# A change to a kernel

A Trainium2 kernel in Tile. Each change is traced through the code before it is run; then its result is given, and at the end why.

## The inputs

From the reference program:

~~~python
D_MODEL = 1024
BATCH = 1
SEQ = 512
DEPTH = 2
HEAD_DIM = 64
ATT_HEADS = (3 * D_MODEL) // (8 * HEAD_DIM)
ATT_KV_HEADS = ATT_HEADS // 3
ATT_WIDTH = ATT_HEADS * HEAD_DIM
ATT_KV_WIDTH = ATT_KV_HEADS * HEAD_DIM
WINDOW = 128
BLOCK = 128
ROPE_DIM = HEAD_DIM // 4
ROPE_THETA = 500000.0
DN_HEADS = (3 * D_MODEL) // (8 * HEAD_DIM)
DN_WIDTH = DN_HEADS * HEAD_DIM
DN_CONV = 5
DN_CHUNK = 64
RW_HEADS = (D_MODEL - ATT_WIDTH - DN_WIDTH) // HEAD_DIM
RW_WIDTH = RW_HEADS * HEAD_DIM
W_RANK = 64
A_RANK = 64
G_RANK = 128
RW_IN = 3 * RW_WIDTH + W_RANK + A_RANK + G_RANK
D_FF = (11 * D_MODEL) // 4
FFN_CONV = 3
NORM_EPS = 1e-6
RW_LN_EPS = 64e-5
IN_SPLITS = (ATT_WIDTH, ATT_KV_WIDTH, ATT_KV_WIDTH, 3 * DN_WIDTH, DN_WIDTH,
             2 * DN_HEADS, 2 * DN_HEADS, RW_IN)
N_IN = sum(IN_SPLITS)
kernel_name = 'hybrid_parallel_head_encoder'
~~~

The reference program's inputs, by name, type and shape:

~~~text
x: float32 [1, 512, 1024]
positions: int32 [1, 512]
norm_mix: float32 [2, 1024]
w_in: float32 [2, 1024, 3224]
attn_sink: float32 [2, 6]
dn_conv: float32 [2, 5, 1152]
dn_a_log: float32 [2, 2, 6]
dn_dt_bias: float32 [2, 2, 6]
dn_norm: float32 [2, 64]
rw_mu: float32 [2, 2, 1024]
rw_w0: float32 [2, 2, 256]
rw_w_up: float32 [2, 2, 64, 256]
rw_a0: float32 [2, 2, 256]
rw_a_up: float32 [2, 2, 64, 256]
rw_g_up: float32 [2, 128, 256]
rw_k_k: float32 [2, 256]
rw_k_a: float32 [2, 256]
rw_r_k: float32 [2, 4, 64]
rw_ln_w: float32 [2, 256]
rw_ln_b: float32 [2, 256]
w_out: float32 [2, 1024, 1024]
norm_ffn: float32 [2, 1024]
ffn_w_up: float32 [2, 1024, 5632]
ffn_conv: float32 [2, 3, 5632]
ffn_w_down: float32 [2, 2816, 1024]
norm_final: float32 [1024]
~~~

## The kernel

This version passes the check below. Parts that the changes do not touch are left out, as marked.

~~~python
import math
from contextlib import ExitStack
import numpy as np
import concourse.bass as bass
from concourse import mybir
F32 = mybir.dt.float32
F32R = mybir.dt.float32r
I32 = mybir.dt.int32
AF = mybir.ActivationFunctionType
ALU = mybir.AluOpType
AX = mybir.AxisListType
P = 128
T = 512
D = 1024
KT = 8
DEPTH = 2
NCH = 8
CL = 64
D_FF = 2816
NFT = D_FF // P
NPAIR_DN = 3
NPAIR_RW = 2
EPS = 1e-6
RW_EPS = 64e-5
DEC = math.exp(-0.5)
NEG = -1e30
COL_Q, COL_K, COL_V = 0, 384, 512
COL_DQKV, COL_Z, COL_AB, COL_RW = 640, 1792, 2176, 2200
CONSTS = {}
def _const_array():
    cols = []
    def add(name, a):
        a = np.asarray(a, np.float32)
        full = np.zeros((P, a.shape[1]), np.float32)
        full[: a.shape[0]] = a
        at = sum(c.shape[1] for c in cols)
        CONSTS[name] = (at, a.shape[1])
        cols.append(full)
    i = np.arange(P)
    add("ones", np.ones((P, P)))
# ... lines 41 to 47 left out
    for name, v in (("eps", EPS), ("rweps", RW_EPS), ("one", 1.0), ("halfpi", math.pi / 2)):
        add(name, np.full((P, 1), v))
    add("ident", np.eye(P))
    add("bd1", (i[:, None] // 64 == i[None, :] // 64))
    rot = np.zeros((P, P))
# ... lines 53 to 57 left out
    kk = np.arange(384)
    add("attm", np.where(np.abs(kk[None, :] - 128 - i[:, None]) <= 128, 0.0, NEG))
    s, t = (i % 64)[:, None], np.arange(64)[None, :]
    add("mb", -np.concatenate([s < t, s <= t], 1).astype(np.float32))
# ... lines 62 to 75 left out
_CONST = _const_array()
PARAM_ROWS = [("norm_mix", 8), ("norm_ffn", 8), ("rw_mu", 16), ("rw_w0", 4), ("rw_a0", 4), ("rw_k_k", 2), ("rw_k_a", 2), ("rw_r_k", 2),
              ("rw_ln_w", 2), ("rw_ln_b", 2), ("dn_norm", 1), ("dn_dt_bias", 1), ("dn_a_log", 1), ("norm_final", 8), ("dn_conv", 45), ("ffn_conv", 132)]
PARAM_AT = {name: sum(k for _, k in PARAM_ROWS[:i]) for i, (name, _) in enumerate(PARAM_ROWS)}
NPAR = sum(k for _, k in PARAM_ROWS)
def _param_array(inputs):
    layers = []
    for l in range(DEPTH):
        parts = []
        for name, k in PARAM_ROWS:
            a = np.asarray(inputs[name], np.float32)
            a = a if name == "norm_final" else a[l]
            if name == "dn_norm":
                a = np.concatenate([a, a])
            elif name in ("dn_dt_bias", "dn_a_log"):
                a = np.concatenate([a.reshape(-1), np.zeros(P - a.size, np.float32)])
            parts.append(a.reshape(k, P))
        layers.append(np.concatenate(parts).T)
    return np.ascontiguousarray(np.stack(layers, 1))
def trunk(tc, t, out):
    nc = tc.nc
    V, S, G, PE = nc.vector, nc.scalar, nc.gpsimd, nc.tensor
    mult, add, sub, mx, mn = ALU.mult, ALU.add, ALU.subtract, ALU.max, ALU.min
    ctx = ExitStack()
    cp = ctx.enter_context(tc.tile_pool(name="cp", bufs=1))
    bp = ctx.enter_context(tc.tile_pool(name="bp", bufs=1))
    psp = ctx.enter_context(tc.tile_pool(name="psp", bufs=8, space=bass.MemoryType.PSUM))
    dp = ctx.enter_context(tc.tile_pool(name="dp", bufs=1, space=bass.MemoryType.DRAM))
    uid = [0]
    def nm(s):
        uid[0] += 1
        return f"{s}{uid[0]}"
    PS_BUFS = {"j": 2, "r": 3, "d": 2, "o": 1}
    T_BUFS = {"r": 6, "d": 4}
    def ps(stream, shape=(P, T)):
        return psp.tile(list(shape), F32, tag="ps" + stream, bufs=PS_BUFS[stream], name=nm("ps"))
    def p4(*free, dt=F32):
        return bp.tile([P, *free], dt, tag="p4", bufs=19, name=nm("p4"))
    def t2(stream, *free, dt=F32):
        return bp.tile([P, *(free or (T,))], dt, tag="t" + stream, bufs=T_BUFS[stream], name=nm("t" + stream))
    def cv(*free, dt=F32):
        return bp.tile([P, *(free or (T,))], dt, tag="cv", bufs=9, name=nm("cv"))
    def at_(*free, dt=F32):
        return bp.tile([P, *(free or (T,))], dt, tag="at", bufs=6, name=nm("at"))
    x4 = p4
    def sm(*free):
        return bp.tile([P, *free], F32, tag="sm", bufs=7, name=nm("sm"))
    def tiny(*free, tag="tiny"):
        return bp.tile([P, *free], F32, tag=tag, bufs=1 if len(free) > 1 else 3, name=nm(tag))
    cst = cp.tile([P, _CONST.shape[1]], F32, name="cst")
    par = cp.tile([P, DEPTH, NPAR], F32, name="par")
    n0, n1 = CONSTS["ident"][0], PARAM_AT["dn_conv"]
    nc.sync.dma_start(par[:, :, :n1], t["params"][:, :, :n1])
    def C(name):
        a, n = CONSTS[name]
        return cst[:, a : a + n]
    ident, bd1, ones = C("ident"), C("bd1"), C("ones")
    at = PARAM_AT
    fconv = [par[:, l, at["ffn_conv"] :] for l in range(DEPTH)]
    par_all, par = par, [par[:, l, :] for l in range(DEPTH)]
    xk = t["xt"]
    def new_x():
        a = [x4(2, T) for _ in range(4)]
        return [a[k // 2][:, k % 2, :] for k in range(KT)]
    x0 = new_x()
    ahead = []
    for k in range(KT):
# ... lines 143 to 145 left out
        if k == 3 or k == KT - 1:
            raw = bp.tile([P, 4, P], F32, tag="wr", bufs=3, name=nm("wr"))
            nc.sync.dma_start(raw, t["w_in"][0].rearrange("(k p) m -> p k m", p=P)[:, k - 3 : k + 1, COL_RW : COL_RW + P])
            ahead.append(raw)
    cols, abias, acoef = [], [], []
    sinkb = [cp.tile([P, 6], F32, name=nm("sink")) for _ in range(DEPTH)]
    def late_params():
        nc.sync.dma_start(cst[:, n0:], t["consts"][:, n0:])
        nc.sync.dma_start(par_all[:, :, n1:], t["params"][:, :, n1:])
        for l in range(DEPTH):
            nc.sync.dma_start(sinkb[l], t["attn_sink"][l].unsqueeze(0).broadcast_to([P, 6]))
    def derive_params():
        for l in range(DEPTH):
            pt = par[l]
            pc = lambda name, n: pt[:, at[name] : at[name] + n]
            dv = cp.tile([P, 24], F32, name=nm("dv"))
            V.tensor_tensor(dv[:, 0:8], pt[:, at["rw_mu"] : at["rw_mu"] + 8], pt[:, at["rw_mu"] + 8 : at["rw_mu"] + 16], add)
            V.tensor_scalar(dv[:, 0:8], dv[:, 0:8], -1.0, 1.0, mult, add)
            V.tensor_scalar(dv[:, 8:10], pc("rw_k_k", 2), -1.0, None, mult)
            V.tensor_scalar(dv[:, 10:12], pc("rw_k_a", 2), -1.0, 1.0, mult, add)
            V.tensor_scalar(dv[:, 12:16], pc("rw_w0", 4), -1.0, None, mult)
            V.tensor_scalar(dv[:, 16:20], pc("rw_a0", 4), -1.0, None, mult)
            cols.append(dv)
            S.activation(dv[:, 20:21], pc("dn_a_log", 1), AF.Exp)
            V.tensor_scalar(dv[:, 20:21], dv[:, 20:21], -1.0, None, mult)
            abias.append(pc("dn_dt_bias", 1)[:24])
            acoef.append(dv[:24, 20:21])
    def exp_ln_tables():
        tc.keep_in_program_order(S.preload_act_table_set("natural_log_exp_and_others"))
    exp_ln_tables()
    cos_t = cp.tile([P, T], F32, name="cos_t")
    sin_t = cp.tile([P, T], F32, name="sin_t")
    def rotary_tables():
        pi_ = t2("d", T, dt=I32)
        nc.sync.dma_start(pi_, t["positions"].broadcast_to([P, T]))
        ang, nr, rr = t2("d"), t2("d"), t2("d")
        V.tensor_copy(ang, pi_)
        V.tensor_scalar(ang, ang, C("freq"), None, mult)
        MAGIC = 1.5 * 2.0**23
        V.tensor_scalar(nr, ang, 1.0 / (2 * math.pi), MAGIC, mult, add)
        V.tensor_scalar(nr, nr, MAGIC, None, sub)
        c1 = 6.28125
        c2 = float(np.float32(2 * math.pi - c1))
# ... lines 189 to 192 left out
        V.scalar_tensor_tensor(rr, nr, -c3, rr, mult, add)
        V.tensor_scalar(rr, rr, 3.14159, -3.14159, mn, mx)
        S.activation(sin_t, rr, AF.Sin)
        V.scalar_tensor_tensor(nr, rr, -1.0, rr, mult, mx)
        S.activation(cos_t, nr, AF.Sin, bias=C("halfpi"), scale=-1.0)
        exp_ln_tables()
    xdram = dp.tile([P, KT, T], F32, name="xd")
    def split(src, gcol, tag, k):
        hi = bp.tile([P, T], F32R, tag=f"hh{k}", bufs=1, name=nm("hh"))
        lo = bp.tile([P, T], F32R, tag=f"hl{k}", bufs=1, name=nm("hl"))
        if gcol is None:
            S.activation(hi, src, AF.Copy)
            V.tensor_tensor(lo, src, hi.bitcast(F32), sub)
        else:
            S.activation(hi, src, AF.Copy, scale=gcol)
            V.scalar_tensor_tensor(lo, src, gcol, hi.bitcast(F32), mult, sub)
        return hi, lo
    class Norm:
        def __init__(self, gcols):
            self.g, self.parts, self.acc, self.sums = gcols, [None] * KT, None, None
            self.rb = bp.tile([P, T], F32, tag="rb", bufs=1, name=nm("rb"))
# ... lines 214 to 235 left out
    WK = 4
    def weights(pieces, nk, m=P):
        parts = []
        for k0 in range(0, nk, WK):
            k1 = min(nk, k0 + WK)
            n = k1 - k0
            if ahead:
                raw = ahead.pop(0)
            else:
                raw = bp.tile([P, WK, m], F32, tag="wr", bufs=3, name=nm("wr"))
                for dst, src in pieces(raw[:, :n, :], k0, k1):
                    nc.sync.dma_start(dst, src)
            hi = bp.tile([P, WK, m], F32R, tag="wh", bufs=3, name=nm("wh"))
            lo = bp.tile([P, WK, m], F32R, tag="wl", bufs=3, name=nm("wl"))
            S.activation(hi[:, :n, :], raw[:, :n, :], AF.Copy)
            G.tensor_tensor(lo[:, :n, :], raw[:, :n, :], hi[:, :n, :].bitcast(F32), sub)
            parts += [(hi[:, k, :], lo[:, k, :]) for k in range(n)]
        return parts
    def product(o, w, x):
        n = len(w)
        for k in range(n):
            (wh, wl), (xh, xl) = w[k], x[k]
            PE.matmul(o, wh, xh, start=k == 0, stop=False)
            PE.matmul(o, wh, xl, start=False, stop=False)
            PE.matmul(o, wl, xh, start=False, stop=k == n - 1)
    def proj(l, parts, c0, m=P, heads=None):
        w = t["w_in"][l].rearrange("(k p) m -> p k m", p=P)
        def pieces(raw, k0, k1):
            if heads is None:
                return [(raw, w[:, k0:k1, c0 : c0 + m])]
            return [(raw[:, :, 64 * i : 64 * i + 64], w[:, k0:k1, c0 + 64 * h : c0 + 64 * h + 64]) for i, h in enumerate(heads)]
        o = ps("j")
        product(o[:m, :], weights(pieces, KT, m), parts)
        return o
    def sigmoid(dst, src, bias=0.0, scale=1.0):
        S.activation(dst, src, AF.Exp, bias=bias, scale=-scale)
        sigmoid_tail(dst)
    def sigmoid_tail(dst):
        S.activation(dst, dst, AF.Ln, bias=C("one")[: dst.shape[0]])
        S.activation(dst, dst, AF.Exp, scale=-1.0)
    def rsqrt(dst, src, eps, scale=1.0):
        S.activation(dst, src, AF.Ln, bias=C(eps), scale=scale)
        S.activation(dst, dst, AF.Exp, scale=-0.5)
    def chunk_sums(dst, src, backward):
        q0 = src.base_partition()
        m = C("smask")[q0 : q0 + src.shape[0]]
        if backward:
            dst, src = dst[:, ::-1], src[:, ::-1]
        V.tensor_tensor_scan(dst, m, src, 0.0, mult, add)
    def tok_major(st, src, evac):
        pk = ps(st)
        for j in range(4):
            PE.transpose(pk[:, P * j : P * j + P], src[:, P * j : P * j + P], ident)
        v = pk.rearrange("p (j h d) -> p j h d", h=2, d=CL)
        for e in range(2):
            for h in range(2):
                evac(slice(64 * h, 64 * h + 64), slice(e, NCH, 2), v[64 * e : 64 * e + 64, :, h, :])
    def c8(a):
        return a.rearrange("p (c t) -> p c t", t=CL)
    def run(g):
        while True:
            try:
                next(g)
            except StopIteration as e:
                return e.value
    def invert(dpk, upper, E, work):
        L = p4(32, 32)
        if upper:
            V.transpose(L, dpk.rearrange("q p t -> q t p"))
        else:
            V.transpose(L.rearrange("p s t -> p t s"), dpk.rearrange("q p t -> q t p"))
        yield
        for j in range(1, 31):
            r = 31 - j
            tmp = work[:, : r * j].rearrange("p (r j) -> p r j", j=j)
            E.tensor_tensor(tmp, L[:, j + 1 : 32, j : j + 1].broadcast_to([P, r, j]), L[:, j : j + 1, 0:j].broadcast_to([P, r, j]), mult)
            E.tensor_tensor(L[:, j + 1 : 32, 0:j], L[:, j + 1 : 32, 0:j], tmp, add)
            yield
        Lf = L.rearrange("p a b -> p (a b)")
        G.memset(Lf[:, 0:1024:33], 1.0)
        o1, o2 = p4(32, 32), p4(32, 32)
        nat, swp = L, L.rearrange("p a b -> p b a")
        V.transpose(o1.rearrange("q p c -> q c p"), nat if upper else swp)
        V.transpose(o2.rearrange("q p c -> q c p"), swp if upper else nat)
        return o1, o2
    def finish_inverse(st, o1, o2, units, upper, sign):
        ra, rb = (0, 32) if upper else (32, 0)
        n = len(units)
        for g0 in range(0, n, 16):
            grp = units[g0 : g0 + 16]
            py = ps(st)
            yt = t2(st, 16, 32)
            for i, (p, mt, c) in enumerate(grp):
                for h in (0, 64):
                    PE.matmul(py[h + rb : h + rb + 32, 32 * i : 32 * i + 32], mt[h + ra : h + ra + 32, c, rb : rb + 32], o2[h + ra : h + ra + 32, p, :], start=True, stop=True)
            for h in (0, 64):
                S.activation(yt[h + rb : h + rb + 32, : len(grp), :], py[h + rb : h + rb + 32, : 32 * len(grp)].rearrange("q (p c) -> q p c", c=32), AF.Copy)
            pw = ps(st)
            for i, (p, mt, c) in enumerate(grp):
                for h in (0, 64):
                    PE.matmul(pw[h + ra : h + ra + 32, 32 * i : 32 * i + 32], yt[h + rb : h + rb + 32, i, :], o1[h + rb : h + rb + 32, p, :], start=True, stop=True)
            for i in range(0, len(grp), 8):
                mt = grp[i][1]
                for h in (0, 64):
                    S.activation(mt[h + ra : h + ra + 32, :, rb : rb + 32], pw[h + ra : h + ra + 32, 32 * i : 32 * i + 256].rearrange("q (p c) -> q p c", c=32), AF.Copy, scale=sign)
        for i in range(0, n, 8):
            p, mt, _ = units[i]
            for h in range(0, P, 32):
                S.activation(mt[h : h + 32, :, h % 64 : h % 64 + 32], o1[h : h + 32, p : p + 8, :], AF.Copy)
    def token_shift(l, o, i, rb, dst):
        u = t2("r")
        V.tensor_tensor(u, o, rb, mult)
        S.activation(dst, u, AF.Copy, scale=cols[l][:, i : i + 1])
        mu = at["rw_mu"]
        V.scalar_tensor_tensor(dst[:, 1:], u[:, :-1], par[l][:, mu + i : mu + i + 1], dst[:, 1:], mult, add)
        V.scalar_tensor_tensor(dst[:, :-1], u[:, 1:], par[l][:, mu + 8 + i : mu + 9 + i], dst[:, :-1], mult, add)
    def rwkv_prep(l, pr_, st, wau):
        pt, dv = par[l], cols[l]
# ... lines 354 to 366 left out
        pp, ip = p4(2, T), sw
        S.activation(pp, sw, AF.Exp, scale=-DEC)
        S.activation(ip, sw, AF.Exp, scale=DEC)
        kcol = pt[:, at["rw_k_k"] + pr_ : at["rw_k_k"] + pr_ + 1]
        sq = t2("r")
        S.activation(sq, k, AF.Square, scale=kcol)
        pn = ps("r")
        PE.matmul(pn, bd1, sq, start=True, stop=True)
# ... lines 375 to 381 left out
        PE.matmul(pb, bd1, rk, start=True, stop=True)
# ... lines 383 to 385 left out
        nb, kt = p4(2, T), p4(2, T)
# ... lines 387 to 397 left out
        vt = cv(NCH, CL)
# ... lines 399 to 428 left out
        for d in range(2):
# ... lines 430 to 432 left out
            tk = t2("r", NCH, CL)
            tok_major("r", kt[:, d, :], lambda ph, cs, a: S.activation(tk[ph, cs, :], a, AF.Copy))
            pu, pk = ps("r", (P, NCH, CL)), ps("r", (P, NCH, CL))
            for c in range(NCH):
                for h in (0, 64):
                    hs = slice(h, h + 64)
                    PE.matmul(pu[hs, step(c, d), :], gks[d][hs, c, 0:64], vt[hs, c, :], start=True, stop=True)
                    PE.matmul(pk[hs, step(c, d), :], tk[hs, c, :], vt[hs, c, :], start=True, stop=True)
            S.activation(uv[:, d], pu, AF.Copy)
            V.tensor_tensor(kv[:, d], pk, pcs[:, pr_, d, :].unsqueeze(2).broadcast_to([P, NCH, CL]), mult)
        py = ps("r")
        for c in range(NCH):
            for h in (0, 64):
                hs = slice(h, h + 64)
                PE.matmul(py[hs, CL * c : CL * c + CL], vt[hs, c, :], gks[0][hs, c, 64:128], start=True, stop=False)
                PE.matmul(py[hs, CL * c : CL * c + CL], vt[hs, c, :], gks[1][hs, c, 127:63:-1], start=False, stop=True)
        S.activation(st["y"][:, pr_, :], py, AF.Copy)
        st["ar"] += ars
        st["gb"] += gbs
        st["tb"].append(tb)
        st["uv"].append(uv)
        st["kv"].append(kv)
    def gram(dst, lhs, ar, mask):
        for c0 in range(0, NCH, 4):
            pg = ps("r")
            for c in range(c0, c0 + 4):
                for h in (0, 64):
                    PE.matmul(pg[h : h + 64, P * (c - c0) : P * (c - c0) + P], lhs[h : h + 64, CL * c : CL * c + CL], ar[h : h + 64, c, :], start=True, stop=True)
            V.tensor_tensor(dst[:, c0 : c0 + 4, :], pg.rearrange("p (c t) -> p c t", t=P), C(mask).unsqueeze(1).broadcast_to([P, 4, P]), mult)
    def both(a, step):
        c = min(step, NCH - 1 - step)
        return a[:, :, c : NCH - c : NCH - 1 - 2 * c, :], step >= NCH // 2
    def rwkv_scan(st):
        ar, gb, tb, uv, kv, pcs = st["ar"], st["gb"], st["tb"], st["uv"], st["kv"], st["pc"]
        y = st["y"].rearrange("p a (c t) -> p a c t", t=CL)
        units = [(u, u // 2, u % 2, slice(h, h + 64)) for u in range(4) for h in (0, 64)]
        state = rest = None
        for step in range(NCH):
            ch = [step, NCH - 1 - step]
            if state is not None:
                pt1 = ps("r", (P, 4, CL))
                for u, p, d, hs in units:
                    PE.matmul(pt1[hs, u, :], ar[u][hs, ch[d], 0:64], state[hs, u, :], start=True, stop=True)
                t1 = sm(4, CL)
                for p in range(2):
                    V.tensor_tensor(t1[:, 2 * p : 2 * p + 2, :], pt1[:, 2 * p : 2 * p + 2, :], uv[p][:, :, step, :], add)
                rest(0)
            psa = ps("r", (P, 4, CL))
            for u, p, d, hs in units:
                PE.matmul(psa[hs, u, :], gb[u][hs, ch[d], 0:64], uv[p][hs, d, step, :] if state is None else t1[hs, u, :], start=True, stop=True)
            sa = sm(4, CL)
            V.tensor_copy(sa, psa)
            old = state
            rt = [slice(64, 128), slice(127, 63, -1)]
            if old is not None:
                rest(1)
            if step < NCH - 1:
                if old is not None:
                    xs = sm(4, CL)
                    G.tensor_tensor(xs, old, pcs[:, :, :, step : step + 1].rearrange("p a d o -> p (a d) o").broadcast_to([P, 4, CL]), mult)
                    for p in range(2):
                        G.tensor_tensor(xs[:, 2 * p : 2 * p + 2, :], xs[:, 2 * p : 2 * p + 2, :], kv[p][:, :, step, :], add)
                pst = ps("r", (P, 4, CL))
                for u, p, d, hs in units:
                    PE.matmul(pst[hs, u, :], tb[p][hs, d, ch[d], :], sa[hs, u, :], start=True, stop=True)
                state = sm(4, CL)
                if old is not None:
                    V.tensor_tensor(state, pst, xs, add)
                else:
                    for p in range(2):
                        V.tensor_tensor(state[:, 2 * p : 2 * p + 2, :], pst[:, 2 * p : 2 * p + 2, :], kv[p][:, :, step, :], add)
            def rest(half, step=step, ch=ch, sa=sa, old=old, py=[]):
                if half == 0:
                    py.append(ps("o", (P, 2, 2, CL)))
                py = py[0]
                for u, p, d, hs in units[4 * half : 4 * half + 4]:
                    if old is not None:
                        PE.matmul(py[hs, p, d, :], old[hs, u, :], ar[u][hs, ch[d], rt[d]], start=True, stop=False)
                    PE.matmul(py[hs, p, d, :], sa[hs, u, :], gb[u][hs, ch[d], rt[d]], start=old is None, stop=True)
                if half == 0:
                    return
                dst, rev = both(y, step)
                V.tensor_tensor(dst, py[:, :, ::-1, :] if rev else py, dst, add)
            if step == NCH - 1:
                rest(0)
                rest(1)
            yield
    def rwkv_out(l, st, pr_, dst):
        y = st["y"][:, pr_, :]
        bv, g = t2("r"), t2("r")
        nc.sync.dma_start(bv, st["aside"][:, pr_, :])
        nc.sync.dma_start(g, st["aside"][:, 2 + pr_, :])
        pm = ps("r")
        PE.matmul(pm, bd1, y, start=True, stop=True)
        yc = y
        V.scalar_tensor_tensor(yc, pm, -1.0 / 64, y, mult, add)
        sq = t2("r")
        S.activation(sq, yc, AF.Square)
        pv = ps("r")
        PE.matmul(pv, bd1, sq, start=True, stop=True)
        rs = t2("r")
        rsqrt(rs, pv, "rweps", 1.0 / 64)
        V.tensor_tensor(yc, yc, rs, mult)
        pt = par[l]
        V.tensor_scalar(yc, yc, pt[:, at["rw_ln_w"] + pr_ : at["rw_ln_w"] + pr_ + 1], pt[:, at["rw_ln_b"] + pr_ : at["rw_ln_b"] + pr_ + 1], mult, add)
        V.tensor_tensor(yc, yc, bv, add)
        V.tensor_tensor(yc, yc, g, mult)
        return yc
    def dn_conv(l, o, i, rb, dst):
        u = t2("d")
        V.tensor_tensor(u, o, rb, mult)
        w = lambda tap: par[l][:, at["dn_conv"] + 9 * tap + i : at["dn_conv"] + 9 * tap + i + 1]
        S.activation(dst, u, AF.Copy, scale=w(2))
        for tap in (0, 1, 3, 4):
            s = tap - 2
            if s < 0:
                V.scalar_tensor_tensor(dst[:, -s:], u[:, :s], w(tap), dst[:, -s:], mult, add)
            else:
                V.scalar_tensor_tensor(dst[:, :-s], u[:, s:], w(tap), dst[:, :-s], mult, add)
        sg = t2("d")
        sigmoid(sg, dst)
        V.tensor_tensor(dst, dst, sg, mult)
    def dn_gates(l, o, rb, scr, st):
        y = t2("d")
        V.tensor_tensor(y[:24], o[:24], rb[:24], mult)
        V.tensor_scalar(y[:24], y[:24], C("absign")[:24], abias[l], mult, add)
        e, w, lw = t2("d"), t2("d"), t2("d")
        V.scalar_tensor_tensor(e[:24], y[:24], -1.0, y[:24], mult, mn)
        S.activation(e[:24], e[:24], AF.Exp)
        V.tensor_scalar(w[:24], e[:24], 1.0, None, add)
        S.activation(lw[:24], w[:24], AF.Ln)
        V.scalar_tensor_tensor(e[:24], w[:24], -1.0, e[:24], add, sub)
        S.activation(w[:24], lw[:24], AF.Exp, scale=-1.0)
        V.tensor_tensor(e[:24], e[:24], w[:24], mult)
        V.tensor_tensor(lw[:24], lw[:24], e[:24], sub)
        V.scalar_tensor_tensor(y[:24], y[:24], 0.0, lw[:24], mx, add)
        rt = t2("d")
        G.memset(rt, 0.0)
        V.tensor_scalar(rt[64:88], y[:24], acoef[l], None, mult)
        chunk_sums(rt[0:12], rt[64:76], False)
        chunk_sums(rt[32:44], rt[64:76], True)
        nc.scalar.dma_start(scr[0:6], rt[0:6])
        nc.scalar.dma_start(scr[6:12], rt[38:44])
        pn = ps("d", (P, NCH, 12))
        for c in range(NCH):
            for hh in range(2):
                PE.matmul(pn[64 * hh : 64 * hh + 64, c, :], rt[:, CL * c : CL * c + CL], C("sel")[:, 12 * hh : 12 * hh + 12], start=True, stop=True)
        nb = tiny(NPAIR_DN, 2, NCH, tag="nb")
        V.tensor_copy(nb.rearrange("p a d c -> p c (a d)"), pn[:, :, 0:6])
        for d in range(2):
            S.activation(st["eg"][:, :, d, :: 1 - 2 * d].rearrange("p a c -> p c a"), pn[:, :, 6 + d : 12 : 2], AF.Exp, scale=-1.0)
        return nb
    def dn_prep(l, pr_, st, qkv, nb, scr):
        q, k, v = qkv
        rk, rq = t2("d"), t2("d")
        for src, rs in ((k, rk), (q, rq)):
            sq = t2("d")
            S.activation(sq, src, AF.Square)
            pn = ps("d")
            PE.matmul(pn, bd1, sq, start=True, stop=True)
            rsqrt(rs, pn, "eps")
        V.tensor_tensor(k, k, rk, mult)
        V.scalar_tensor_tensor(q, q, 0.125, rq, mult, mult)
        e, eg = p4(2, T), p4(2, T)
        sv = scr.rearrange("(d h) t -> h d t", d=2)
        for hh in range(2):
            nc.scalar.dma_start(e[64 * hh : 64 * hh + 64], sv[2 * pr_ + hh].unsqueeze(0).broadcast_to([64, 2, T]))
        S.activation(eg, e, AF.Exp)
        gl, sc = st["gl"], st["sc"]
        ev = e.rearrange("p d (c t) -> p d c t", t=CL)
        for d, tt in ((0, 63), (1, 0)):
            od = slice(None, None, 1 - 2 * d)
            V.tensor_tensor(sc[:, pr_, d, od], ev[:, d, :, tt], nb[:, pr_, d, :], add)
            S.activation(gl[:, pr_, d, od], ev[:, d, :, tt], AF.Exp)
        S.activation(sc[:, pr_], sc[:, pr_], AF.Exp)
        V.tensor_tensor(ev, ev, nb[:, pr_].unsqueeze(3).broadcast_to([P, 2, NCH, CL]), add)
        dm = C("dnm").rearrange("p (d t) -> p d t", d=2)
        V.tensor_tensor(ev, ev, dm.unsqueeze(2).broadcast_to([P, 2, NCH, CL]), add)
        S.activation(e, e, AF.Exp)
        rms = [p4(NCH, P), p4(NCH, P)]
        for c0 in range(0, NCH, 4):
            pg = ps("d", (P, 4, 2, CL))
            for c in range(c0, c0 + 4):
                for h in (0, 64):
                    hs = slice(h, h + 64)
                    cs = slice(CL * c, CL * c + CL)
                    PE.matmul(pg[hs, c - c0, 0, :], k[hs, cs], k[hs, cs], start=True, stop=True)
                    PE.matmul(pg[hs, c - c0, 1, :], k[hs, cs], q[hs, cs], start=True, stop=True)
            for d in range(2):
                V.tensor_tensor(rms[d][:, c0 : c0 + 4, :].rearrange("p c (a t) -> p c a t", a=2), pg, ev[:, d, c0 : c0 + 4, :].unsqueeze(2).broadcast_to([P, 4, 2, CL]), mult)
        V.tensor_tensor(eg, eg, q.unsqueeze(1).broadcast_to([P, 2, T]), mult)
        kv = p4(2, NCH, CL)
        for i, src in enumerate((k, v)):
            tok_major("d", src, lambda ph, cs, a: S.activation(kv[ph, i, cs, :], a, AF.Copy))
        st["rm"].append(rms)
        st["k"].append(k)
        st["qg"].append(eg)
        st["kv"].append(kv)
    def dn_scan(st):
        rm, kt, qg, kv, gl, eg, sc = st["rm"], st["k"], st["qg"], st["kv"], st["gl"], st["eg"], st["sc"]
        o = [a.rearrange("p a (c t) -> p a c t", t=CL) for a in st["o"]]
        state = rest = None
        NU = 6
        units = [(u, u // 2, u % 2, slice(h, h + 64)) for u in range(NU) for h in (0, 64)]
        flat = lambda a, step: a[:, :, :, step : step + 1].rearrange("p a d o -> p (a d) o").broadcast_to([P, NU, CL])
        for step in range(NCH):
            ch = [step, NCH - 1 - step]
            cs = [slice(CL * c, CL * c + CL) for c in ch]
            if state is not None:
                if step < NCH - 1:
                    gs = sm(NU, CL)
                    G.tensor_tensor(gs, state, flat(gl, step), mult)
                pk = ps("d", (P, NU, CL))
                for u, p, d, hs in units:
                    PE.matmul(pk[hs, u, :], kt[p][hs, cs[d]], state[hs, u, :], start=True, stop=True)
                t1 = sm(NU, CL)
                V.tensor_tensor(t1, pk, flat(eg, step), mult)
                for p in range(NPAIR_DN):
                    vv, rev = both(kv[p][:, 1:2], step)
                    tt = t1[:, 2 * p : 2 * p + 2, :].unsqueeze(1)
                    if rev:
                        tt = t1[:, 2 * p + 1 : 2 * p - 1 if p else None : -1, :].unsqueeze(1)
                    V.tensor_tensor(tt, vv, tt, sub)
                rest(0)
            pw = ps("d", (P, NU, CL))
            for u, p, d, hs in units:
                PE.matmul(pw[hs, u, :], rm[p][d][hs, ch[d], 0:64], kv[p][hs, 1, ch[d], :] if state is None else t1[hs, u, :], start=True, stop=True)
            old = state
            if old is not None:
                rest(1)
            w = sm(NU, CL)
            if step < NCH - 1:
                ws = sm(NU, CL)
                V.tensor_tensor(ws, pw, flat(sc, step), mult)
                S.activation(w, pw, AF.Copy)
                pst = ps("d", (P, NU, CL))
                for u, p, d, hs in units:
                    PE.matmul(pst[hs, u, :], kv[p][hs, 0, ch[d], :], ws[hs, u, :], start=True, stop=True)
                state = sm(NU, CL)
                if old is None:
                    V.tensor_copy(state, pst)
                else:
                    V.tensor_tensor(state, pst, gs, add)
            else:
                S.activation(w, pw, AF.Copy)
            def rest(half, step=step, ch=ch, cs=cs, w=w, old=old, po=[]):
                if half == 0:
                    po.append(ps("o", (P, NPAIR_DN, 2, CL)))
                po = po[0]
                for u, p, d, hs in units[6 * half : 6 * half + 6]:
                    if old is not None:
                        PE.matmul(po[hs, p, d, :], old[hs, u, :], qg[p][hs, d, cs[d]], start=True, stop=False)
                    PE.matmul(po[hs, p, d, :], w[hs, u, :], rm[p][d][hs, ch[d], 64:128], start=old is None, stop=True)
                if half == 0:
                    return
                for p0, p1, oo in ((0, 2, o[0]), (2, 3, o[1][:, 0:1])):
                    dst, rev = both(oo, step)
                    src = po[:, p0:p1]
                    if rev:
                        src = src[:, :, ::-1, :]
                    if step < NCH // 2:
                        S.activation(dst, src, AF.Copy)
                    else:
                        V.tensor_tensor(dst, src, dst, add)
            if step == NCH - 1:
                rest(0)
                rest(1)
            yield
    def dn_out(l, st, pr_, zs):
        o = st["o"][pr_ // 2][:, pr_ % 2, :]
        sq = t2("d")
        S.activation(sq, o, AF.Square)
        pv = ps("d")
        PE.matmul(pv, bd1, sq, start=True, stop=True)
        rs = t2("d")
        rsqrt(rs, pv, "eps", 1.0 / 64)
        y = o
        V.scalar_tensor_tensor(y, o, par[l][:, at["dn_norm"] : at["dn_norm"] + 1], rs, mult, mult)
        V.tensor_tensor(y, y, zs, mult)
        return y
    def rope(o, rb, scale, dst):
        q = t2("r")
        V.scalar_tensor_tensor(q, o, scale, rb, mult, mult)
        pr = ps("r")
        PE.matmul(pr, C("rot"), q, start=True, stop=True)
        V.tensor_tensor(dst, pr, sin_t, mult)
        G.tensor_tensor(q, q, cos_t, mult)
        V.tensor_tensor(dst, dst, q, add)
    def attn_head(st, l, tq, q, k, vt, dst):
        for nb in range(4):
            k0, k1 = max(0, nb - 1), min(3, nb + 1)
            nk = k1 - k0 + 1
            W = P * nk
            m0 = P * (k0 - nb + 1)
            qs = slice(P * nb, P * nb + P)
            scs = [cv(384), cv(384)]
            mxt = tiny(2, tag="mx")
            for g in range(2):
                hs = slice(64 * g, 64 * g + 64)
                pss = ps(st[0])
                PE.matmul(pss[:, :W], q[hs, qs], k[hs, P * k0 : P * k0 + W], start=True, stop=True)
                V.tensor_tensor_reduce(scs[g][:, :W], pss[:, :W], C("attm")[:, m0 : m0 + W], 1.0, sinkb[l][:, tq + 3 * g : tq + 3 * g + 1], add, mx, mxt[:, g : g + 1])
            sk = sinkb[l][:, tq : 6 : 3]
            nmx = tiny(2, tag="nmx")
            es = tiny(2, tag="es")
            V.tensor_tensor(es, sk, mxt, sub)
            V.tensor_scalar(nmx, mxt, -1.0, None, mult)
            S.activation(es, es, AF.Exp)
            den = tiny(2, tag="den")
            for g in range(2):
                S.activation(scs[g][:, :W], scs[g][:, :W], AF.Exp, bias=nmx[:, g : g + 1], accum_out=den[:, g : g + 1])
            V.tensor_tensor(den, den, es, add)
            V.reciprocal(den, den)
            po = ps(st[0], (P, 2, CL))
            for g in range(2):
                pp = ps(st[0])
                for j in range(nk):
                    PE.transpose(pp[:, P * j : P * j + P], scs[g][:, P * j : P * j + P], ident)
                pt = t2(st[0])
                S.activation(pt[:, :W], pp[:, :W], AF.Copy)
                for j in range(nk):
                    PE.matmul(po[:, g, :], pt[:, P * j : P * j + P], vt[:, k0 + j, 64 * g : 64 * g + 64], start=j == 0, stop=j == nk - 1)
            o = tiny(2, CL, tag="ao")
            V.tensor_tensor(o, po, den.unsqueeze(2).broadcast_to([P, 2, CL]), mult)
            pt = ps(st[0], (P, P))
            PE.transpose(pt, o.rearrange("p g d -> p (g d)"), ident)
            S.activation(dst[:, qs], pt, AF.Copy)
            yield
    def layer(l, norm, xd, last):
        parts, rb = norm.parts, norm.rb
        rw = {"ar": [], "gb": [], "tb": [], "uv": [], "kv": []}
        rw["y"] = p4(2, T)
        rw["aside"] = dp.tile([P, 4, T], F32, name=nm("aside"))
        rkv = [p4(2, T) for _ in range(4)]
        rw["r"], rw["k"], rw["v"] = ([a[:, 0, :], a[:, 1, :]] for a in rkv[:3])
        rw["wa"], gd = rkv[3][:, 0, :], rkv[3][:, 1, :]
        wa = rw["wa"]
        for i in range(8):
            o = proj(l, parts, COL_RW + P * i)
            if i == 0 and l == 0:
                derive_params()
            token_shift(l, o, i, rb, rkv[i // 2][:, i % 2, :])
            if i == 2 and l == 0:
                late_params()
            if i == 3:
                wau = bp.tile([P, 2, 256], F32, tag="wau", name=nm("wau"))
                nc.sync.dma_start(wau[0:64], t["rw_w_up"][l].rearrange("d r c -> r d c"))
                nc.sync.dma_start(wau[64:128], t["rw_a_up"][l].rearrange("d r c -> r d c"))
                gup = bp.tile([P, 256], F32, tag="gup", name=nm("gup"))
                nc.sync.dma_start(gup, t["rw_g_up"][l])
        if l == 0:
            rotary_tables()
        S.activation(wa[0:64], wa[0:64], AF.Exp, scale=2.0)
        S.activation(wa[0:64], wa[0:64], AF.Ln, bias=C("one")[0:64])
        S.activation(wa[0:64], wa[0:64], AF.Exp, scale=-1.0)
        V.tensor_scalar(wa[0:64], wa[0:64], -2.0, 1.0, mult, add)
        sigmoid(gd, gd)
        for pr_ in range(2):
            pg = ps("r")
            PE.matmul(pg, gup[:, P * pr_ : P * pr_ + P], gd, start=True, stop=True)
            g = t2("r")
            S.activation(g, pg, AF.Copy)
            nc.sync.dma_start(rw["aside"][:, 2 + pr_, :], g)
        rw["pc"] = tiny(2, 2, NCH, tag="pc")
        rw["dpk"] = p4(32, 32)
        def attn_proj():
            o = proj(l, parts, COL_K)
            k = at_()
            rope(o, rb, 1.0, k)
            yield k
            o = proj(l, parts, COL_V)
            av = t2("r")
            V.tensor_tensor(av, o, rb, mult)
            pv = ps("r")
            for j in range(4):
                PE.transpose(pv[:, P * j : P * j + P], av[:, P * j : P * j + P], ident)
            vt = at_(4, P)
            S.activation(vt, pv.rearrange("p (j m) -> p j m", m=P), AF.Copy)
            yield vt
            for tq in range(3):
                o = proj(l, parts, COL_Q, heads=(tq, tq + 3))
                q = at_()
                rope(o, rb, 0.125, q)
                yield q
        def gate_proj(pr_, z):
            o = proj(l, parts, COL_Z + P * pr_)
            sg = t2("r")
            V.tensor_tensor(z, o, rb, mult)
            sigmoid(sg, z)
            V.tensor_tensor(z, z, sg, mult)
        dn = {"rm": [], "k": [], "qg": [], "kv": []}
        for key in ("gl", "sc", "eg"):
            dn[key] = tiny(NPAIR_DN, 2, NCH, tag=key)
        scr = dp.tile([12, T], F32, name=nm("scr"))
        def dn_proj(pr_):
            qkv = []
            for i in (3 + pr_, pr_, 6 + pr_):
                o = proj(l, parts, COL_DQKV + P * i)
                dst = cv()
                dn_conv(l, o, i, rb, dst)
                qkv.append(dst)
            return qkv[1], qkv[0], qkv[2]
        yt, stream = [], ["d"]
        def attention():
            for tq in range(3):
                yt.append(at_())
                yield from attn_head(stream, l, tq, heads[2 + tq], heads[0], heads[1], yt[tq])
        rwkv_prep(l, 0, rw, wau)
        o = proj(l, parts, COL_AB, 24)
        nb = dn_gates(l, o, rb, scr, dn)
        qkv = [dn_proj(0)]
        ap, att = attn_proj(), attention()
        heads = [next(ap) for _ in range(2)]
        rwkv_prep(l, 1, rw, wau)
        heads += ap
        o1, o2 = run(invert(rw["dpk"], True, V, t2("r")))
        finish_inverse("r", o1, o2, [(8 * u + c, rw["gb"][u], c) for u in range(4) for c in range(NCH)], True, 1.0)
        for i, _ in enumerate(rwkv_scan(rw)):
            if i == 1:
                dn_prep(l, 0, dn, qkv[0], nb, scr)
            if i in (3, 5):
                qkv.append(dn_proj(len(qkv)))
            next(att)
        for i in (1, 2):
            dn_prep(l, i, dn, qkv[i], nb, scr)
        stream[0] = "r"
        yr = [rwkv_out(l, rw, pr_, None) for pr_ in range(2)]
        dpks = []
        for d in range(2):
            dpk = p4(32, 32)
            G.memset(dpk[:, 24:32, :], 0.0)
            for p in range(NPAIR_DN):
                for h in range(0, P, 32):
                    S.activation(dpk[h : h + 32, 8 * p : 8 * p + 8, :], dn["rm"][p][d][h : h + 32, :, h % 64 : h % 64 + 32], AF.Copy, scale=-1.0)
            dpks.append(dpk)
        work = cv()
        fw, bw = invert(dpks[0], True, V, work[:, :256]), invert(dpks[1], False, G, work[:, 256:])
        zss = []
        for i in range(31):
            next(bw)
            next(fw)
            if i % 10 == 9:
                zss.append(cv())
                gate_proj(i // 10, zss[-1])
            if i % 4 == 3:
                next(att, None)
        inv = [run(fw), run(bw)]
        for d in range(2):
            finish_inverse("d", *inv[d], [(8 * p + c, dn["rm"][p][d], c) for p in range(3) for c in range(NCH)], d == 0, -1.0)
        for _ in att:
            pass
        mixed = [split(y, None, "h", i) for i, y in enumerate(yt + yr)]
        dn["o"] = [p4(2, T), p4(2, T)]
        x1 = new_x()
        wo = t["w_out"][l]
        cs = [slice(P * j, P * j + P) for j in range(KT)]
        def out_first(j):
            def pieces(raw, k0, k1):
                if k0:
                    return [(raw, wo[896:1024, cs[j]].unsqueeze(1))]
                att = [(raw[64 * g : 64 * g + 64, 0:3, :], wo[192 * g : 192 * g + 192, cs[j]].rearrange("(a p) m -> p a m", p=64)) for g in range(2)]
                return att + [(raw[:, 3, :], wo[768:896, cs[j]])]
            xo = t2("r")
            nc.sync.dma_start(xo, xd[:, j, :])
            o = ps("j")
            product(o, weights(pieces, 5), mixed)
            V.tensor_tensor(x1[j], o, xo, add)
        for i, _ in enumerate(dn_scan(dn)):
            out_first(i)
        yd = [dn_out(l, dn, pr_, zss[pr_]) for pr_ in range(NPAIR_DN)]
        mixed = [split(y, None, "h", 5 + i) for i, y in enumerate(yd)]
        nf = Norm(par[l][:, at["norm_ffn"] : at["norm_ffn"] + 8])
        for j in range(KT):
            o = ps("j")
            product(o, weights(lambda raw, k0, k1: [(raw, wo[384:768, cs[j]].rearrange("(a p) m -> p a m", p=P))], 3), mixed)
            V.tensor_tensor(x1[j], o, x1[j], add)
            nf.tile_done(j, x1[j])
        wu = t["ffn_w_up"][l].rearrange("(k p) m -> p k m", p=P)
        gt = []
        for f in range(NFT):
            acts = []
            for half in range(2):
                i = half * NFT + f
                o = ps("jrrd"[i % 4])
                product(o, weights(lambda raw, k0, k1: [(raw, wu[:, k0:k1, P * i : P * i + P])], KT), nf.parts)
                u, a = t2("dr"[half]), t2("rd"[half])
                V.tensor_tensor(u, o, nf.rb, mult)
                w = lambda tap: fconv[l][:, 44 * tap + i : 44 * tap + i + 1]
                S.activation(a, u, AF.Copy, scale=w(1))
                V.scalar_tensor_tensor(a[:, 1:], u[:, :-1], w(0), a[:, 1:], mult, add)
                V.scalar_tensor_tensor(a[:, :-1], u[:, 1:], w(2), a[:, :-1], mult, add)
                if half == 0:
                    S.activation(a, a, AF.Silu)
                acts.append(a)
            V.tensor_tensor(acts[0], acts[0], acts[1], mult)
            if f < 15:
                gt_ = p4(2, T, dt=F32R)
                hi, lo = gt_[:, 0, :], gt_[:, 1, :]
            else:
                hi, lo = [(cv if f < 19 else at_)(dt=F32R) for _ in range(2)]
            S.activation(hi, acts[0], AF.Copy)
            V.tensor_tensor(lo, acts[0], hi.bitcast(F32), sub)
            gt.append((hi, lo))
        exp_ln_tables()
        wd = t["ffn_w_down"][l].rearrange("(k p) m -> p k m", p=P)
        nn = Norm(None if last else par[l + 1][:, at["norm_mix"] : at["norm_mix"] + 8])
        for j in range(KT):
            o = ps("j")
            product(o, weights(lambda raw, k0, k1: [(raw, wd[:, k0:k1, P * j : P * j + P])], NFT), gt)
            V.tensor_tensor(x1[j], o, x1[j], add)
            nn.tile_done(j, x1[j])
        return x1, nn
    norm = Norm(par[0][:, at["norm_mix"] : at["norm_mix"] + 8])
    for k in range(KT):
        norm.tile_done(k, x0[k], True)
    xd = xk
    for l in range(DEPTH):
        x, norm = layer(l, norm, xd, l == DEPTH - 1)
        xd = xdram
        if l < DEPTH - 1:
            for k in range(KT):
                nc.sync.dma_start(xd[:, k, :], x[k])
    nfw = at["norm_final"]
    for k in range(KT):
        V.scalar_tensor_tensor(x[k], x[k], par[0][:, nfw + k : nfw + k + 1], norm.rb, mult, mult)
        nc.sync.dma_start(out[:, k, :], x[k])
    ctx.close()
_INS = ["w_in", "attn_sink", "rw_w_up", "rw_a_up", "rw_g_up", "w_out", "ffn_w_up", "ffn_w_down", "positions"]
def _arrays(inputs):
    arrays = {name: np.ascontiguousarray(inputs[name]) for name in _INS}
    arrays["xt"] = np.ascontiguousarray(np.asarray(inputs["x"])[0].T.reshape(KT, P, T).transpose(1, 0, 2))
    arrays["params"] = _param_array(inputs)
    arrays["consts"] = _CONST
    return arrays
def kernel(**inputs):
    import concourse.bacc as _bacc
    import concourse.tile as _tile
    from concourse.bass_utils import run_bass_kernel_spmd as _run
    nc = _bacc.Bacc("TRN2", target_bir_lowering=False, num_devices=1)
    arrays, args = _arrays(inputs), {}
    for name, a in arrays.items():
        args[name] = nc.dram_tensor(name, a.shape, mybir.dt.from_np(a.dtype), kind="ExternalInput").ap()
    out = nc.dram_tensor("out", (P, KT, T), F32, kind="ExternalOutput").ap()
# ... lines 976 to 980 left out
~~~

## The check

Each version is built for the chip and then run in the instruction-level simulator with its race detector on. The run must end, and the outputs must be finite and agree with the reference within bounds. A version can fail by a data race, a semaphore race, a deadlock, NaN or inf, wrong values, a read of memory that it has not written, or a refusal by the build. The simulator fills memory that was never written with NaN and refuses most reads of bytes that still belong to an earlier tile. Tile gives a tile its slot at its first write; tiles of one tag take their slots in the order in which the code first writes them, while other ready work may be reordered; a deadlock over slots is found when the kernel is built.

## Change 1, to the kernel above

~~~diff
--- before.py
+++ after.py
@@ -105,8 +105,8 @@
     def nm(s):
         uid[0] += 1
         return f"{s}{uid[0]}"
-    PS_BUFS = {"j": 2, "r": 3, "d": 2, "o": 1}
-    T_BUFS = {"r": 6, "d": 4}
+    PS_BUFS = {"j": 2, "r": 2, "d": 2, "a": 2}
+    T_BUFS = {"r": 5, "d": 3}
     def ps(stream, shape=(P, T)):
         return psp.tile(list(shape), F32, tag="ps" + stream, bufs=PS_BUFS[stream], name=nm("ps"))
     def p4(*free, dt=F32):
@@ -114,12 +114,14 @@
     def t2(stream, *free, dt=F32):
         return bp.tile([P, *(free or (T,))], dt, tag="t" + stream, bufs=T_BUFS[stream], name=nm("t" + stream))
     def cv(*free, dt=F32):
-        return bp.tile([P, *(free or (T,))], dt, tag="cv", bufs=9, name=nm("cv"))
+        return bp.tile([P, *(free or (T,))], dt, tag="cv", bufs=8, name=nm("cv"))
     def at_(*free, dt=F32):
-        return bp.tile([P, *(free or (T,))], dt, tag="at", bufs=6, name=nm("at"))
+        return bp.tile([P, *(free or (T,))], dt, tag="at", bufs=5, name=nm("at"))
+    def sct():
+        return bp.tile([P, 384], F32, tag="sct", bufs=6, name=nm("sc"))
     x4 = p4
     def sm(*free):
-        return bp.tile([P, *free], F32, tag="sm", bufs=7, name=nm("sm"))
+        return bp.tile([P, *free], F32, tag="sm", bufs=6, name=nm("sm"))
     def tiny(*free, tag="tiny"):
         return bp.tile([P, *free], F32, tag=tag, bufs=1 if len(free) > 1 else 3, name=nm(tag))
     cst = cp.tile([P, _CONST.shape[1]], F32, name="cst")
@@ -503,7 +505,7 @@
                         V.tensor_tensor(state[:, 2 * p : 2 * p + 2, :], pst[:, 2 * p : 2 * p + 2, :], kv[p][:, :, step, :], add)
             def rest(half, step=step, ch=ch, sa=sa, old=old, py=[]):
                 if half == 0:
-                    py.append(ps("o", (P, 2, 2, CL)))
+                    py.append(ps("r", (P, 2, 2, CL)))
                 py = py[0]
                 for u, p, d, hs in units[4 * half : 4 * half + 4]:
                     if old is not None:
@@ -677,7 +679,7 @@
                 S.activation(w, pw, AF.Copy)
             def rest(half, step=step, ch=ch, cs=cs, w=w, old=old, po=[]):
                 if half == 0:
-                    po.append(ps("o", (P, NPAIR_DN, 2, CL)))
+                    po.append(ps("d", (P, NPAIR_DN, 2, CL)))
                 po = po[0]
                 for u, p, d, hs in units[6 * half : 6 * half + 6]:
                     if old is not None:
@@ -718,46 +720,54 @@
         V.tensor_tensor(dst, pr, sin_t, mult)
         G.tensor_tensor(q, q, cos_t, mult)
         V.tensor_tensor(dst, dst, q, add)
-    def attn_head(st, l, tq, q, k, vt, dst):
-        for nb in range(4):
+    def attention(l, k, vt, qs):
+        def scores(tq, nb):
+            q = qs[tq]
             k0, k1 = max(0, nb - 1), min(3, nb + 1)
-            nk = k1 - k0 + 1
-            W = P * nk
+            W = P * (k1 - k0 + 1)
             m0 = P * (k0 - nb + 1)
-            qs = slice(P * nb, P * nb + P)
-            scs = [cv(384), cv(384)]
-            mxt = tiny(2, tag="mx")
+            rows = slice(P * nb, P * nb + P)
+            sc = [sct(), sct()]
+            mxt, nmx, es, den = (tiny(2, tag=x) for x in ("mx", "nmx", "es", "den"))
             for g in range(2):
                 hs = slice(64 * g, 64 * g + 64)
-                pss = ps(st[0])
-                PE.matmul(pss[:, :W], q[hs, qs], k[hs, P * k0 : P * k0 + W], start=True, stop=True)
-                V.tensor_tensor_reduce(scs[g][:, :W], pss[:, :W], C("attm")[:, m0 : m0 + W], 1.0, sinkb[l][:, tq + 3 * g : tq + 3 * g + 1], add, mx, mxt[:, g : g + 1])
-            sk = sinkb[l][:, tq : 6 : 3]
-            nmx = tiny(2, tag="nmx")
-            es = tiny(2, tag="es")
-            V.tensor_tensor(es, sk, mxt, sub)
+                pss = ps("a")
+                PE.matmul(pss[:, :W], q[hs, rows], k[hs, P * k0 : P * k0 + W], start=True, stop=True)
+                V.tensor_tensor_reduce(sc[g][:, :W], pss[:, :W], C("attm")[:, m0 : m0 + W], 1.0, sinkb[l][:, tq + 3 * g : tq + 3 * g + 1], add, mx, mxt[:, g : g + 1])
+            V.tensor_tensor(es, sinkb[l][:, tq : 6 : 3], mxt, sub)
             V.tensor_scalar(nmx, mxt, -1.0, None, mult)
             S.activation(es, es, AF.Exp)
-            den = tiny(2, tag="den")
             for g in range(2):
-                S.activation(scs[g][:, :W], scs[g][:, :W], AF.Exp, bias=nmx[:, g : g + 1], accum_out=den[:, g : g + 1])
+                S.activation(sc[g][:, :W], sc[g][:, :W], AF.Exp, bias=nmx[:, g : g + 1], accum_out=den[:, g : g + 1])
             V.tensor_tensor(den, den, es, add)
             V.reciprocal(den, den)
-            po = ps(st[0], (P, 2, CL))
+            return tq, rows, k0, k1 - k0 + 1, sc, den
+        def finish(tq, rows, k0, nk, sc, den):
+            pts = []
             for g in range(2):
-                pp = ps(st[0])
+                pp = ps("a")
                 for j in range(nk):
-                    PE.transpose(pp[:, P * j : P * j + P], scs[g][:, P * j : P * j + P], ident)
-                pt = t2(st[0])
-                S.activation(pt[:, :W], pp[:, :W], AF.Copy)
+                    PE.transpose(pp[:, P * j : P * j + P], sc[g][:, P * j : P * j + P], ident)
+                pt = sct()
+                S.activation(pt[:, : P * nk], pp[:, : P * nk], AF.Copy)
+                pts.append(pt)
+            po = ps("a", (P, 2, P))
+            for g in range(2):
                 for j in range(nk):
-                    PE.matmul(po[:, g, :], pt[:, P * j : P * j + P], vt[:, k0 + j, 64 * g : 64 * g + 64], start=j == 0, stop=j == nk - 1)
+                    PE.matmul(po[:, 0, 64 * g : 64 * g + 64], pts[g][:, P * j : P * j + P], vt[:, k0 + j, 64 * g : 64 * g + 64], start=j == 0, stop=j == nk - 1)
             o = tiny(2, CL, tag="ao")
-            V.tensor_tensor(o, po, den.unsqueeze(2).broadcast_to([P, 2, CL]), mult)
-            pt = ps(st[0], (P, P))
-            PE.transpose(pt, o.rearrange("p g d -> p (g d)"), ident)
-            S.activation(dst[:, qs], pt, AF.Copy)
-            yield
+            V.tensor_tensor(o, po[:, 0, :].rearrange("p (g d) -> p g d", g=2), den.unsqueeze(2).broadcast_to([P, 2, CL]), mult)
+            PE.transpose(po[:, 1, :], o.rearrange("p g d -> p (g d)"), ident)
+            S.activation(qs[tq][:, rows], po[:, 1, :], AF.Copy)
+        before = None
+        for tq in range(3):
+            for nb in range(4):
+                now = scores(tq, nb)
+                if before:
+                    finish(*before)
+                    yield
+                before = now
+        finish(*before)
     def layer(l, norm, xd, last):
         parts, rb = norm.parts, norm.rb
         rw = {"ar": [], "gb": [], "tb": [], "uv": [], "kv": []}
@@ -832,19 +842,16 @@
                 dn_conv(l, o, i, rb, dst)
                 qkv.append(dst)
             return qkv[1], qkv[0], qkv[2]
-        yt, stream = [], ["d"]
-        def attention():
-            for tq in range(3):
-                yt.append(at_())
-                yield from attn_head(stream, l, tq, heads[2 + tq], heads[0], heads[1], yt[tq])
         rwkv_prep(l, 0, rw, wau)
         o = proj(l, parts, COL_AB, 24)
         nb = dn_gates(l, o, rb, scr, dn)
         qkv = [dn_proj(0)]
-        ap, att = attn_proj(), attention()
+        ap = attn_proj()
         heads = [next(ap) for _ in range(2)]
         rwkv_prep(l, 1, rw, wau)
         heads += ap
+        yt = heads[2:]
+        att = attention(l, *heads[:2], yt)
         o1, o2 = run(invert(rw["dpk"], True, V, t2("r")))
         finish_inverse("r", o1, o2, [(8 * u + c, rw["gb"][u], c) for u in range(4) for c in range(NCH)], True, 1.0)
         for i, _ in enumerate(rwkv_scan(rw)):
@@ -855,7 +862,6 @@
             next(att)
         for i in (1, 2):
             dn_prep(l, i, dn, qkv[i], nb, scr)
-        stream[0] = "r"
         yr = [rwkv_out(l, rw, pr_, None) for pr_ in range(2)]
         dpks = []
         for d in range(2):
@@ -913,7 +919,7 @@
             acts = []
             for half in range(2):
                 i = half * NFT + f
-                o = ps("jrrd"[i % 4])
+                o = ps("jrda"[i % 4])
                 product(o, weights(lambda raw, k0, k1: [(raw, wu[:, k0:k1, P * i : P * i + P])], KT), nf.parts)
                 u, a = t2("dr"[half]), t2("rd"[half])
                 V.tensor_tensor(u, o, nf.rb, mult)
@@ -929,7 +935,7 @@
                 gt_ = p4(2, T, dt=F32R)
                 hi, lo = gt_[:, 0, :], gt_[:, 1, :]
             else:
-                hi, lo = [(cv if f < 19 else at_)(dt=F32R) for _ in range(2)]
+                hi, lo = [(cv if f < 19 else at_ if f < 21 else lambda dt: t2("d", dt=dt))(dt=F32R) for _ in range(2)]
             S.activation(hi, acts[0], AF.Copy)
             V.tensor_tensor(lo, acts[0], hi.bitcast(F32), sub)
             gt.append((hi, lo))
~~~

### Trace

1. The diff, hunk by hunk.
 - `PS_BUFS` becomes j2, r2, d2, a2, so tag "pso" goes and "psa" comes. `T_BUFS` becomes r5, d3.
 - `cv` goes 9 to 8, `at` 6 to 5, `sm` 7 to 6. A new tag "sct" has 6 slots of [P, 384] F32.
 - `rest` in `rwkv_scan` takes its bank from "psr", and `rest` in `dn_scan` takes its bank from "psd".
 - `attn_head` becomes `attention` with `scores` and `finish`, pipelined by one block. It uses "psa", "sct" and the tiny tags, and writes its output over `qs[tq]`.
 - `layer` sets `yt = heads[2:]`, creates `att` after the heads exist, and drops `stream`.
 - The FFN rotates banks through "jrda", and the last `hi, lo` (f = 21) come from tag "td".

2. Space. PSUM has 2+2+2+2 = 8 banks, and the Trainium skill (PSUM) gives eight banks. In SBUF the change frees four slots of 2048 B (tr, td, cv, at) and one sm slot of 6*64*4 = 1536 B, 9728 B in all. It adds 6*1536 = 9216 B. The total shrinks by 512 B, so space is no issue.

3. `rwkv_scan` with two "psr" banks. At a middle step `pt1` is written and read into `t1`. `rest(0)` then writes the previous step's `py`, and `psa` takes the other bank after `pt1` is released. `rest(1)` finishes `py` and its reader drains it. `pst` needs a bank, and `py` can release one without `pst`. No more than two are live, and at `yield` no `py` is half open, because `rest` is only called in the next step. At the last step, `rest(0)` and `rest(1)` run before the yield. This place holds.

4. `dn_scan` with two "psd" banks. The order is `pk`, `po`, `pw`, (`rest(1)` drains `po`), `pst`. `pk` is read into `t1` before `pw` is needed, and `t1`'s reader chain does not need `pw`. `pst` takes the bank `po` gives back. `sm` at a middle step: old state, `gs`, the previous `w`, `t1`, `ws`, new `w` make six; the new `state` is written after `old` and the previous `w` have their last readers in `rest`, and `t1` is read by `pw`. Six slots suffice.

5. Attention slots. In trip 0, `scores(0,0)` holds two sct. In trip 1, `scores(0,1)` brings this to four, and `finish` adds two `pt`, making six. All are written without waiting for a seventh. In trip 2 the new pair reuses trip 0's pair, whose last readers are the transposes. "psa": `pp`, `pp`, then `po`. The first `pp` is drained by its Copy, so two banks serve. For `mx`, `nmx`, `es`, `den` the rule `len(free) > 1` is false, so each has three slots and at most two are live.

6. Does writing `qs[tq][:, rows]` destroy a query still wanted? `finish(tq, nb)` comes after `scores(tq, nb)`, which was the only reader of those 128 columns. `scores(tq, nb+1)` reads other columns. The output block is [g,d] by row, and partitions 64g..64g+63 hold head g, as before. The PSUM groups: g = 0 ends at j = nk-1 before g = 1 starts on disjoint columns, and the transpose into `po[:, 1, :]` comes after `o` has read the first half. Nothing accumulates across that clear.

7. Generator count: 12 blocks give 11 yields. The scan takes 8 by `next(att)`, then `next(att, None)` and the final `for _ in att` exhaust it and run the last `finish`. All of `yt` is written before `split`.

8. "at" with five slots: `k`, `vt` and three `q` make exactly five, with no separate outputs. In the FFN, f = 19 and 20 take four. "cv" with eight: before the scan `qkv[0]` holds three plus the transient `vt`. After `dn_prep(0)` one `k` stays, and two more projections bring seven. Later three `k`, `work` and three `zss` also make seven. In the FFN, f = 15..18 take eight.

9. "td" with three slots, place by place. `rotary_tables`: `pi_`, `ang`, `nr`, `rr`; `pi_` is last read by `V.tensor_copy(ang, pi_)`, so `rr` can take its slot, and three are live (some lines there are left out). `dn_conv`: `u` and `sg`. `dn_prep`: `sq`, `rk`, a second `sq`, `rq`; the first `sq` is free after its matmul. At f = 21, `acts[1]` plus `hi`, `lo` fit once `u` is consumed.

10. `dn_gates` is not edited but draws on "td". Tile by tile in first-write order:
 - `V.tensor_tensor(y[:24], o[:24], rb[:24], mult)` gives `y` slot 0.
 - `V.scalar_tensor_tensor(e[:24], y[:24], -1.0, y[:24], mult, mn)` gives `e` slot 1.
 - `V.tensor_scalar(w[:24], e[:24], 1.0, None, add)` gives `w` slot 2.
 - `S.activation(lw[:24], w[:24], AF.Ln)` needs a fourth slot.

11. Can any of the three be released before `lw` is written?
 - `w` is read by this very instruction and then rewritten by `S.activation(w[:24], lw[:24], AF.Exp, scale=-1.0)`, which needs `lw`.
 - `e` is later multiplied by that `w` and read by `V.tensor_tensor(lw[:24], lw[:24], e[:24], sub)`, which needs `lw`.
 - `y` is last used in `V.scalar_tensor_tensor(y[:24], y[:24], 0.0, lw[:24], mx, add)` and then for `rt[64:88]`, both behind `lw`.
 So each release waits on `lw`, and `lw`'s slot waits on a release. With four slots, `lw` took the fourth and `rt` could take the one freed by `e` or `w`. With three, the circle has no exit.

12. Could reordering open it? The same-tag first-write order is fixed, and all three holders precede `lw` by data dependence anyway. No other "td" tile helps. Earlier ones being dead only makes the three slots available. The call `nb = dn_gates(l, o, rb, scr, dn)` is unconditional in layer 0. This circle therefore exists on every schedule.

13. `rwkv_prep` and `tile_done` are partly left out, so the fit of five "tr" slots and two "psr" banks there is not judged. It is not needed for the finding.

14. Weighing: the attention rewrite, the bank moves and the space all close. The cut of "td" from four to three meets four simultaneously live tiles in `dn_gates`. The forecast is a slot deadlock, to be found when the kernel is built, ahead of any numeric result.

Verdict before the run: it deadlocks (chance of passing: 3 in 100).

### Result

The version deadlocked.

~~~text
DeadlockException: Deadlock detected!
Tile wau1589_8113 (needed by I-8114, InstDMACopy from kernel.py::789) is waiting for a slot of tag 'wau' of pool 'bp' (bufs=1); all of that tag's slots are held by wau77_348.
Tile ps207_1051 (needed by I-1064, InstMatmult from kernel.py::260) is waiting for a slot of tag 'psj' of pool 'psp' (bufs=2); all of that tag's slots are held by ps187_951, ps197_1001.
Tile wh222_1110 (needed by I-1112, InstActivation from kernel.py::252) is waiting for a slot of tag 'wh' of pool 'bp' (bufs=3); all of that tag's slots are held by wh209_1054, wh212_1060, wh219_1104.
Tile wr286_1503 (needed by I-1504, InstDMACopy from kernel.py::249) is waiting for a slot of tag 'wr' of pool 'bp' (bufs=3); all of that tag's slots are held by wr221_1108, wr228_1147, wr231_1153.
Tile td183_913 (needed by I-917, InstActivation from kernel.py::565) is waiting for a slot of tag 'td' of pool 'bp' (bufs=3); all of that tag's slots are held by td180_908, td181_911, td182_912.
If the tiles on a line above must be live at the same time, raise bufs= for their tag or give some of them another tag.
  line 982, in kernel: with _tile.TileContext(nc) as tc:
~~~

## Trying a fix

Steps 10 and 11 found it. The "td" line gives td183 as `lw`, stuck at I-917, with td180, td181 and td182 as `y`, `e` and `w`. A fourth home is needed outside "td": "cv" has room here, and `T_BUFS` stays as changed.

~~~diff
--- before.py
+++ after.py
@@ -559,5 +559,5 @@
         V.tensor_tensor(y[:24], o[:24], rb[:24], mult)
         V.tensor_scalar(y[:24], y[:24], C("absign")[:24], abias[l], mult, add)
-        e, w, lw = t2("d"), t2("d"), t2("d")
+        e, w, lw = t2("d"), t2("d"), cv()
         V.scalar_tensor_tensor(e[:24], y[:24], -1.0, y[:24], mult, mn)
         S.activation(e[:24], e[:24], AF.Exp)
~~~

`y`, `e` and `w` fill "td" while `lw` comes from "cv"; `rt` then takes the slot that `e` or `w` gives back. "cv" holds `lw`, three `qkv` tiles and at most two `vt`, six of eight, and `lw` dies inside `dn_gates`. No space is added. The remaining risk is a later fault that the stop hid, above all in the left-out lines of `rwkv_prep`; the printed counts close, so passing is likely. Chance of passing: 86 in 100.

The patched version passed the check.

The run confirms that `lw` in "cv" lets the build finish and the check pass; it was not run on a chip. It does not measure the "cv" peak: the six are a count over printed lines. The patch cures the fault. `T_BUFS` and `sct` stay as changed, and `lw` is the only tile that the patch adds to "cv". The printed lines show no second place to mend.

## Why change 1 failed

The deciding rule comes from the statement of the check: a tile gets its slot at its first write, and tiles of one tag are first written in code order. That a slot stays held until its tile's last access is not stated there; the message fits it.

Before the change the same lines were protected by `"d": 4`: `lw` took slot four, and `rt` reused the slot of `e` or `w`.

On a chip. The build stops while the instructions are being ordered, so no program exists and nothing reaches a chip.

The trace in hindsight. The forecast of a slot deadlock was right, and steps 10 and 11 decided it. Step 4's list of `sm` tiles in `dn_scan` is wrong, though its conclusion that six slots suffice stands. The `rest` of the previous step reads the state from before that step, while the current `state` stays live until this step's own `rest`, which is called in the next step. Those two states, `gs`, the previous `w` and `t1` make five, `ws` is at most the sixth, and the new `w` can take a slot that `rest(1)` has released. Step 4 is also wrong that the readers of `t1` do not need `pw`: the matmuls that read `t1` write `pw`. Two banks still serve, because `pk` is free once it has been read into `t1`.

Step 13 declined to judge the left-out lines. The patched version settles that doubt for the check: "tr" at five and "psr" at two pass there, as do "td" at three, "cv" at eight, "at" at five, "sm" at six and "sct" at six. Step 9's part on `rotary_tables` leaned on partly left-out lines, and step 8's count for "cv" now has `lw` beside it in `dn_gates`.

To carry over. When a change lowers `bufs` of a shared tag, list every helper that draws on it, unedited ones such as `dn_gates` included, and count the tiles live at each first write. If the holders fill every slot of the tag and the last access of each depends on the tile being placed, the build deadlocks.
